# A change to a kernel

A Trainium2 kernel in raw Bass for eight cores. Each change is traced through the code before it is run; then its result is given, and at the end why.

## The inputs

From the reference program:

~~~python
D_MODEL = 1024
BATCH = 16
SEQ = 2048
DEPTH = 2
N_META = 16
BLOCK = 128
PAD_FRONT = BLOCK - N_META
ATT_HEADS = 8
ATT_KV_HEADS = 2
ATT_HEAD_DIM = 64
ATT_WIDTH = ATT_HEADS * ATT_HEAD_DIM
ATT_KV_WIDTH = ATT_KV_HEADS * ATT_HEAD_DIM
WINDOW = 128
N_BUCKETS = 32
MAX_EXACT = N_BUCKETS // 2
MAX_DISTANCE = 128
RET_HEADS = 4
RET_HEAD_DIM = 128
RET_WIDTH = RET_HEADS * RET_HEAD_DIM
ROT_BASE = 10000.0
CONV_WIDTH = 512
CONV_K = 3
N_BRANCH = 3
BRANCH_WIDTH = 512
SPLITS = (ATT_WIDTH, ATT_KV_WIDTH, ATT_KV_WIDTH, ATT_WIDTH,
          RET_WIDTH, RET_WIDTH, RET_WIDTH, RET_WIDTH,
          CONV_WIDTH, CONV_WIDTH, CONV_WIDTH, CONV_WIDTH,
          N_BRANCH * D_MODEL)
PROJ_WIDTH = 8448
RMS_EPS = 1e-6
GN_EPS = 1e-6
NEG_INF = -1e30
kernel_name = "hybrid_gated_swa_retention_shortconv"
def setup_inputs(seed: int = 0) -> dict:
    key = jax.random.key(seed)
    ks = jax.random.split(key, 10)
    f32 = jnp.float32
    x = jax.random.normal(ks[0], (BATCH, SEQ, D_MODEL), f32)
    meta_tokens = jax.random.normal(ks[1], (N_META, D_MODEL), f32)
    rel_bias = 0.1 * jax.random.normal(ks[2], (N_BUCKETS, ATT_HEADS), f32)
    norm_pre = 1.0 + 0.01 * jax.random.normal(ks[3], (DEPTH, D_MODEL), f32)
    w_in = jax.random.normal(ks[4], (DEPTH, D_MODEL, PROJ_WIDTH), f32) * (D_MODEL ** -0.5)
    conv_w = jax.random.normal(ks[5], (DEPTH, CONV_K, CONV_WIDTH), f32) * (CONV_K ** -0.5)
    attn_sinks = 0.5 * jax.random.normal(ks[6], (DEPTH, ATT_HEADS), f32)
    w_branch = jax.random.normal(ks[7], (DEPTH, N_BRANCH, BRANCH_WIDTH, D_MODEL), f32) * (BRANCH_WIDTH ** -0.5)
    w_out = jax.random.normal(ks[8], (DEPTH, D_MODEL, D_MODEL), f32) * (D_MODEL ** -0.5)
    norm_post = 1.0 + 0.01 * jax.random.normal(ks[9], (DEPTH, D_MODEL), f32)
    return {"x": x, "meta_tokens": meta_tokens, "rel_bias": rel_bias, "norm_pre": norm_pre,
            "w_in": w_in, "conv_w": conv_w, "attn_sinks": attn_sinks, "w_branch": w_branch,
            "w_out": w_out, "norm_post": norm_post}
~~~

## The kernel

This version passes the check below. Parts that the changes do not touch are left out, as marked.

~~~python
import math
from contextlib import ExitStack
import numpy as np
import concourse.bass as bass
import concourse.mybir as mybir
from concourse.bass_utils import run_bass_kernel_spmd
F32 = mybir.dt.float32
BF16 = mybir.dt.bfloat16
I32 = mybir.dt.int32
ALU = mybir.AluOpType
AF = mybir.ActivationFunctionType
AX = mybir.AxisListType
D = 1024
NM = 16
NEG = -1.0e30
RMS_EPS = 1e-6
GN_EPS = 1e-6
N_CORES = 8
NB = 4
CW = NB * 128
LG = [math.log1p(-(2.0 ** (-5.0 - h))) for h in range(4)]
G128 = [math.exp(128.0 * g) for g in LG]
GMETA = [math.exp((NM - 128.0) * g) for g in LG]
def t5_bucket_np(d):
    d = np.asarray(d)
    n = np.maximum(d, 0)
    nf = np.maximum(n, 1).astype(np.float32)
    large = 16 + (np.log(nf / np.float32(16)) / np.float32(math.log(128 / 16)) * np.float32(16)).astype(np.int32)
    large = np.minimum(large, 31)
    return np.where(n < 16, n, large)
def bucket_runs():
    bk = t5_bucket_np(np.arange(128))
    runs = []
    d = 16
    while d < 128:
        e = d
        while e + 1 < 128 and bk[e + 1] == bk[d]:
            e += 1
        runs.append((int(bk[d]), d, e))
        d = e + 1
    return runs
# ... lines 42 to 61 left out
def _cols(a, n):
    return list(range(a, a + n))
def weight_tiles():
    out = [("akv", _cols(512, 256))]
    for i in range(2):
        cols = []
        for t in (2 * i, 2 * i + 1):
            cols += _cols(t * 64, 64) + _cols((4 + t) * 64, 64)
        out.append(("aq%d" % i, cols))
    for nm, base in (("rk", 1792), ("rq", 1280), ("ag", 768), ("rg", 2816), ("cc", 3840), ("cx", 4352),
                     ("cg", 4864), ("cb", 3328)):
        for i in range(2):
            out.append(("%s%d" % (nm, i), _cols(base + 256 * i, 256)))
    out.append(("rv", _cols(2304, 512)))
    for d in range(8):
        cols = []
        for g in range(3):
            cols += _cols(5376 + g * 1024 + d * 128, 128)
        out.append(("m%d" % d, cols))
    return out
def tile_plan():
    plan = {}
    off = 0
    for nm, cols in weight_tiles():
        plan[nm] = (8, len(cols), off)
        off += 8 * 128 * len(cols)
    for d in range(8):
        plan["b%d" % d] = (12, 128, off)
# ... lines 90 to 99 left out
        for nm, cols in weight_tiles():
# ... lines 101 to 108 left out
            t = w_out[l][:, h * 512:(h + 1) * 512].reshape(8, 128, n)
            out[l, off:off + 8 * 128 * n] = t.transpose(1, 0, 2).ravel()
    return out
class Chunk:
    def __init__(self, i, l, s, k, meta, full):
        self.i, self.l, self.s, self.k, self.meta, self.full = i, l, s, k, meta, full
        self.W = NM if meta else CW
        self.nb = 1 if meta else NB
        self.T = NM if meta else 128
def make_chunks(nseq, nck, depth):
    metas, reals = [], []
    i = 0
    for l in range(depth):
        metas.append(Chunk(i, l, None, -1, True, l < depth - 1))
        i += 1
        for s in range(nseq):
            for k in range(nck):
                c = Chunk(i, l, s, k, False, True)
                c.prev = metas[l] if k == 0 else reals[-1]
                c.r = len(reals)
                reals.append(c)
                i += 1
    return metas, reals
G_ORDER = (2, 0, 1)
P1 = ([("k", 0), ("v", 0)] + [("q", t) for t in range(4)] + [("rk", t) for t in range(4)]
      + [("rv", b) for b in range(NB)] + [("rq", t) for t in range(4)])
GATES = ([("ag", t) for t in range(4)] + [("rg", t) for t in range(4)]
         + [("cg", t) for t in range(4)] + [("cb", t) for t in range(4)]
         + [(n, t) for t in range(4) for n in ("cc", "cx")])
LAG = {'xl': 18.06,
       'nsq': 6.0,
       'nrs': 5.99,
       'nmul': 2.6,
       'nstep': 3.76,
       'nT': 0.24,
# ... lines 144 to 150 left out
       'ms2': 0.2,
       'zrs': 0.25,
       'rstep': 0.2,
       'zrstep': 0.2,
       'sk': 0.5,
       'zf': 1.95,
       'zstep': 0.72,
       'za': 0.1,
# ... lines 159 to 177 left out
RSQRT = 8
S_AT = [-0.58, 3.65, 6.51, 12.54, 17.84, 23.61, 33.74, 39.04]
KV_AT = [1.18, 6.25, 24.69, 25.17]
RS_AT = [2.5, 5.0, 8.0, 10.08]
RFIN_AT = [-0.32, 2.32, 3.64, 8.61]
FIRST = {'S': [15.76, 18.29, 20.99, 23.5, 26.0, 31.0, 35.16, 35.65],
# ... lines 184 to 187 left out
def tile_of(nm, t):
    if nm in ("k", "v"):
# ... lines 190 to 200 left out
    return "%s%d" % (nm, t // 2)
def spread(a, b, first=0.0, last=1.0):
    n = len(a)
    at = [(i, 0, j) for j, i in enumerate(range(n))]
    at += [(n * (first + (last - first) * (j + 0.5) / len(b)), 1, j) for j in range(len(b))]
    return [(a if w == 0 else b)[j] for _, w, j in sorted(at)]
def period_units(cur, old):
# ... lines 208 to 221 left out
def groups_of(unit):
    return 0.5 if unit[1] == "br" else 1.0
def make_order(metas, reals):
    jobs = []
    tiles = []
    uses = {}
    starts = [0.0]
    def put(pos, kind, c, a=None):
        jobs.append((pos, len(jobs), kind, c, a))
    def norm(c, p, lead, q, step):
        for b in range(c.nb):
            put(p + b * 0.01, "xl", c, b)
            put(p + lead + b, "nsq", c, b)
        for k in range(RSQRT + 1):
            put(q - LAG["nrs"] + k * LAG["rstep"], "nrs", c, k)
        for b in range(c.nb):
            put(q + b * step - LAG["nmul"], "nmul", c, b)
            put(q + b * step, "nT", c, b)
            put(q + b * step + .1, "hTe", c, b)
    def project(p, nm, t, c):
        if nm in ("rq", "q", "ag", "rg", "cg", "cb", "m") and not c.full:
            return False
        if nm == "v":
            put(p, "pv", c)
# ... lines 246 to 250 left out
        else:
# ... lines 252 to 272 left out
            elif nm == "m":
                put(p + .1, "tme", c, t)
        return True
    def merge(p, nm, t, c):
        if nm == "br":
# ... lines 278 to 280 left out
            if g == G_ORDER[1]:
                put(p + LAG["ms1"], "ms1", c, d)
            if g == G_ORDER[2]:
                put(p + LAG["ms2"], "ms2", c, d)
        else:
            b, h = t
            put(p, "o", c, t)
            put(p + .1, "ze", c, t)
            put(p + .2, "zq", c, t)
            if h == 1 and (b % 2 == 1 or b == c.nb - 1):
                bs = [b - 1, b] if b % 2 else [b]
                for j, e in enumerate(bs):
                    put(p - LAG["xrl"] + .1 * j, "xrl", c, e)
                for k in range(RSQRT + 1):
                    put(p + LAG["zrs"] + k * LAG["zrstep"], "zrs", c, (bs[0], k))
                for j, e in enumerate(bs):
                    for f in range(2):
                        q = p + LAG["zf"] + LAG["zstep"] * (2 * j + f)
                        put(q, "zf", c, (e, f))
                        put(q + LAG["za"], "za", c, (e, f))
                    put(p + LAG["xst"] + j, "xst", c, e)
    for i in range(len(reals) + 1):
        cur = reals[i] if i < len(reals) else None
        old = reals[i - 1] if i else None
        units = period_units(cur, old)
        base = starts[-1]
        starts.append(base + sum(groups_of(x) for x in units))
        if cur is not None:
            lead = [metas[cur.l]] if cur.s == 0 and cur.k == 0 else []
# ... lines 310 to 325 left out
        at = {}
        after = base
        for w, nm, t, c in units:
# ... lines 329 to 333 left out
            key = (c.r, tile_of(nm, t))
            if key not in uses:
                uses[key] = [p - .6, p]
                tiles.append((c.l, c.r) + key[1:])
            for e in grp:
                q = p - .5 if e.meta else p
                if w == "P" or nm == "m":
                    project(q, nm, t, e)
                elif e.full:
                    if not (nm == "o" and t[0] >= e.nb):
                        merge(q, nm, t, e)
            uses[key][1] = p + .05
        if cur is None:
            continue
        for c in lead + [cur]:
# ... lines 349 to 352 left out
            for j in range(2 * c.nb):
# ... lines 354 to 369 left out
                if g == 1:
                    q = max(p + LAG["yaT"], at[("ag", 3)] + 2.0) + .01 * b
                    put(q, "yaT", c, b)
                    put(q + .1, "yag", c, b)
        for c in lead + [cur]:
# ... lines 375 to 393 left out
            if c.full:
                z += LAG["rvs"]
                for k in range(RSQRT + 1):
                    put(z + k * LAG["rstep"], "rvs", c, k)
                z += RSQRT * LAG["rstep"]
                for b in range(c.nb):
                    q = max(z + LAG["rfin"] + RFIN_AT[b], at[("rg", 3)] + 1.6 + .01 * b)
                    put(q, "rfin", c, b)
                    put(q + LAG["yrT"], "yrT", c, b)
                    put(q + LAG["yrT"] + .1, "yrg", c, b)
        for t in range(4):
            put(at[("cx", t)] - .2, "hal", cur, t)
        if i + 1 < len(reals):
            new = reals[i + 1]
            put(at[("rq", 3)] + 1.0, "rtl", new)
            q = at[("m", (7, G_ORDER[2]))] + LAG["nT"] if old is not None else starts[-1] - 12.0
            if new.s == 0 and new.k == 0:
                put(q - LAG["xl"] - 2.0, "gpl", metas[new.l])
                put(q - 7, "gps", metas[new.l])
                norm(metas[new.l], q - LAG["xl"] - .1, 5.0, q - 4, 0.0)
            norm(new, q - LAG["xl"], LAG["nsq"], q, LAG["nstep"])
    return jobs, tiles, uses, starts
def last_state(c, reals, b):
    return (not c.meta) and b == c.nb - 1 and (c.r + 1 == len(reals) or reals[c.r + 1].k == 0)
class Slots:
    def __init__(self, order, place, n, spans):
        self.of, self.last = {}, {}
        free = [-1] * n
        ended = [None] * n
        count = [0] * n
        for x, (kind, c, a) in enumerate(order):
            if kind not in spans:
                continue
            for sub, end in enumerate(spans[kind](c, a)):
                e = place[end]
                s = min(range(n), key=lambda k: free[k])
                if free[s] >= x:
                    held = [(ended[k], free[k] - x) for k in range(n)]
# ... lines 432 to 436 left out
    def __init__(self, e, own=None):
        self.e = e
        self.past = {}
        self.own = own
        self.n = 0
    def wait_ge(self, sem, v):
        if v > self.past.get(sem.name, 0):
            self.past[sem.name] = v
            self.e.wait_ge(sem, v)
    def tick(self):
        self.n += 1
        return self.own, 1
    def now(self):
        return self.own, self.n
RING_KB = 40
BIAS_BEHIND = 4
LEAD = [0.0, []]
N_WSEM = 16
def build_program(nseq=2, nblk=16, depth=2):
    nc = bass.Bass("TRN2", target_bir_lowering=False)
    SL = nblk * 128
    nck = nblk // NB
    plan, total = tile_plan()
    def din(name, shape):
        return nc.dram_tensor(name, list(shape), F32, kind="ExternalInput").ap()
# ... lines 462 to 465 left out
    wp_h = nc.dram_tensor("w_packed", [depth, total], F32, kind="ExternalInput")
# ... lines 467 to 472 left out
    out_d = nc.dram_tensor("out", [nseq, SL, D], F32, kind="ExternalOutput").ap()
    wb_h = nc.dram_tensor("w_bf16", [depth, total], BF16)
    xs_d = nc.dram_tensor("xs", [max(depth - 1, 1), nseq, SL, D], F32).ap()
    xm_d = nc.dram_tensor("xm", [max(depth - 1, 1), NM, D], F32).ap()
    G_h = nc.dram_tensor("Gscr", [8, 384], F32)
    metas, reals = make_chunks(nseq, nck, depth)
    jobs, tiles, uses, starts = make_order(metas, reals)
    ring = RING_KB * 512
    w_off, w_free = {}, {}
# ... lines 482 to 484 left out
    for t, (l, r, nm) in enumerate(tiles):
        kc, n, _ = plan[nm]
        if head + kc * n > ring:
            head = 0
        lo, hi = head, head + kc * n
        head = hi
        over = [x for x in held if x[0] < hi and lo < x[1]]
        rest = [(max(x[0], hi), x[1], x[2]) for x in over if x[1] > hi]
        rest += [(x[0], lo, x[2]) for x in over if x[0] < lo]
        held = [x for x in held if x not in over] + rest + [(lo, hi, t)]
        w_off[t] = lo
        w_free[t] = sorted(x[2] for x in over)
        ready = max([uses[(tiles[x][1], tiles[x][2])][1] for x in w_free[t]] + [-44.5])
        pos_w = max(pos_w, ready)
        if pos_w + LEAD[0] > uses[(r, nm)][0]:
            raise RuntimeError("tile %s of chunk %d comes late: %.1f, used at %.1f" % (nm, r, pos_w, uses[(r, nm)][0]))
        LEAD[1].append(uses[(r, nm)][0] - pos_w)
        first = r % (nseq * nck) == 0 and l == 0
        jobs.append((pos_w + .01, len(jobs), "w", None, t))
        if t == BIAS_BEHIND:
            jobs.append((pos_w + .01, len(jobs), "bld", None, None))
        if first:
            jobs.append((uses[(r, nm)][0] - 2.5, len(jobs), "ws", None, t))
    names = [nm for nm, _ in weight_tiles()] + ["b%d" % d for d in range(8)] + ["o0", "o1"]
    cast = [(l, nm) for l in range(1, depth) for nm in names]
    per = nseq * nck
    for j, (l, nm) in enumerate(cast):
        lo, hi = starts[(l - 1) * per + 2], starts[l * per - 1]
        jobs.append((lo + (hi - lo) * (j % len(names)) / len(names), len(jobs), "bg", None, j))
    jobs.sort(key=lambda x: (x[0], x[1]))
    order = [(k, c, a) for _, _, k, c, a in jobs]
    rank, place = {}, {}
    many = {}
# ... lines 518 to 522 left out
    def ends(c, kind, a):
        return (kind, c.i, a)
# ... lines 525 to 527 left out
    def pj_span(c, a):
        nm, t = a
        k = pj_end[nm]
        return [ends(c, k, a if k in whole else (None if nm == "k" else t))]
    bank = Slots(order, place, 8, {
# ... lines 533 to 546 left out
        "br": lambda c, a: [ends(c, "mixe", a)],
        "o": lambda c, a: [ends(c, "zq", a)],
    })
    NF, NK, NX = 11, 15, 5
# ... lines 551 to 575 left out
    with es:
        def sb(shape, dt, name):
            return es.enter_context(nc.sbuf_tensor(name, list(shape), dt))
        def sem(name):
            return es.enter_context(nc.semaphore(name))
# ... lines 581 to 591 left out
        d_rot, d_gp, d_gq = sem("d_rot"), sem("d_gp"), sem("d_gq")
        d_rel, d_sink, d_cf, d_rotm, d_ident, d_L, d_bias, d_flip = (
            sem(n) for n in ("d_rel", "d_sink", "d_cf", "d_rotm", "d_ident", "d_L", "d_bias", "d_flip"))
        d_conv = sem("d_conv")
        ps = [es.enter_context(nc.psum_tensor("ps%d" % k, [128, 512], F32)) for k in range(8)]
# ... lines 597 to 599 left out
        bias = sb([128, 8, 256], BF16, "bias")
        sink = sb([128, depth * 8], F32, "sink")
        nsink = sb([128, depth * 8], F32, "nsink")
        wcv = sb([128, depth, 3, 4], F32, "wcv")
# ... lines 604 to 626 left out
        hb = [sb([128, D], BF16, "h%d" % k) for k in range(2)]
        junk = sb([128, D], BF16, "junk")
        fb = [sb([128, 512], F32, "f%d" % k) for k in range(NF)]
        kb = [sb([128, 512], BF16, "k%d" % k) for k in range(NK)]
        kmb = [sb([128, NM], BF16, "km%d" % k) for k in range(6)]
        Y = sb([128, 512], F32, "Y")
# ... lines 633 to 635 left out
        Lr, rbT = gpost[0:8, 512:896], gpost[0:8, 896:928]
        nst = [sb([128, 24], F32, "nst%d" % k) for k in range(2)]
        ast = [sb([128, 32], F32, "ast%d" % k) for k in range(5)]
        bst = [sb([128, 24], F32, "bst%d" % k) for k in range(2)]
        rst = [sb([128, 112], F32, "rst%d" % k) for k in range(2)]
        zst = [sb([128, 24], F32, "zst%d" % k) for k in range(2)]
        a_of = Slots(order, place, 5, {"sm": lambda c, a: [ends(c, "yae", a)]})
        n_of = Slots(order, place, 2, {"nsq": lambda c, a: [ends(c, "nmul", c.nb - 1)] if a == 0 else []})
        r_of = Slots(order, place, 2, {"bn": lambda c, a: [ends(c, "rfin", c.nb - 1)] if a == 0 else []})
        z_of = Slots(order, place, 2, {
            "zq": lambda c, a: [ends(c, "zf", (min(a[0] + 1, c.nb - 1), 1))] if a[1] == 0 and a[0] % 2 == 0 else []})
        def at(kind, c, a=None):
            return done[kind], rank[(kind, c.i if c is not None else -1, a)]
        def gone(slot):
            end = slot[1]
            return (done[end[0]], rank[end]) if end is not None else (done["nT"], 0)
        def x_gone(slot):
            s, end, n = slot
            if end is None:
                return done["nmul"], 0
            if end[0] == "xst":
                return d_xs[s], 16 * x_stores[end]
            return done[end[0]], rank[end]
# ... lines 659 to 668 left out
        def x_here(kind, c, a):
            s, n = x_loads[(kind, c.i, a)]
            return d_x[s], 16 * n
        def stored(c, b):
            s, _ = x_loads[("xrl", c.i, b)]
            return d_xs[s], 16 * x_stores[("xst", c.i, b)]
        by_key = {(c.l, c.s, c.k): c for c in metas + reals}
        last_use = {}
        for (kind, c, a) in order:
            if kind == "pj":
                last_use[((c.r if not c.meta else c.l * per), tile_of(*a))] = (kind, c, a)
            elif kind in ("pv", "prv"):
                last_use[((c.r if not c.meta else c.l * per), "akv" if kind == "pv" else "rv")] = (kind, c, a)
            elif kind in ("br", "o"):
                last_use[((c.r if not c.meta else c.l * per), tile_of(kind, a))] = (kind, c, a)
        tile_no = {(r, nm): t for t, (l, r, nm) in enumerate(tiles)}
        st_of = {}
        for t, (l, r, nm) in enumerate(tiles):
            if l == 0 and r == 0:
                st_of[(l, nm)] = len(st_of)
        cast_no = {x: j for j, x in enumerate(cast)}
        by_queue = {}
        n_queue = [0, 0]
        for n, (l, r, nm) in enumerate(tiles):
# ... lines 693 to 695 left out
        def w_there(n):
            q, j = by_queue[n]
            return (d_wc, d_w)[q][j % N_WSEM], 16 * (j // N_WSEM + 1)
        def w_here(c, nm, t=None):
            return w_there(tile_no[(c.r if not c.meta else c.l * per, tile_of(nm, t))])
        def w_view(c, nm, t=None):
            name = tile_of(nm, t)
            n = tile_no[(c.r if not c.meta else c.l * per, name)]
            kc, w, _ = plan[name]
            return wr[:, w_off[n]:w_off[n] + kc * w].rearrange("p (a b) -> p a b", a=kc)
        def buf(c, n):
            return small[n] if c.meta else big[n]
        def gate_of(c, a):
            s = (km_of if c.meta else k_of).of[("tme", c.i, a, 0)]
            return (kmb if c.meta else kb)[s[0]], s
        def hT_of(c):
            return hTm if c.meta else hT[c.r % 2]
        def k_blocks(c, b):
            if c.meta:
                return 0, NM, [(0, NM, Vxm, 0)], 128
            vx = Vx[c.r % 2]
            if c.k == 0 and b == 0:
                return 128 - NM, 128 + NM, [(0, NM, vx, 0), (NM, 128, vx, 1)], 128 - NM
            return b * 128, 256, [(0, 128, vx, b), (128, 128, vx, b + 1)], 0
        def state_of(c, b):
            if b > 0:
                s = yb_of.of[("Ybe", c.i, b - 1, 0)][0]
                return Yb[s], at("Ybe", c, b - 1)
            p = c.prev
            if p.meta:
                return Ybm, at("Ybe", p, 0)
            s = yb_of.of[("Ybe", p.i, p.nb - 1, 0)][0]
            return Yb[s], at("Ybe", p, p.nb - 1)
        def rows_of(c, b):
            return slice((c.k * NB + b) * 128, (c.k * NB + b + 1) * 128)
        def tensor_program(e):
            pe = Turn(e)
            pe.wait_ge(d_ident, 16)
            for kind, c, a in order:
# ... lines 735 to 741 left out
                elif kind == "nT":
# ... lines 743 to 745 left out
                    hh = hb[h_of.of[("nmul", c.i, a, 0)][0]]
                    pe.wait_ge(*at("nmul", c, a))
                    pe.wait_ge(*gone(slot))
                    for k in range(8):
# ... lines 750 to 891 left out
                elif kind == "rO":
# ... lines 893 to 904 left out
                    for h in range(4):
                        sl = slice(h * 128, (h + 1) * 128)
                        ins = e.matmul(ps[slot[0]][0:r, sl], lhsT=it[0:r, h * 128:h * 128 + r], rhs=vv[0:r, a, sl],
                                       start=True, stop=not cross)
                        if cross:
                            ins = e.matmul(ps[slot[0]][0:r, sl], lhsT=qq[:, h, a * 128:a * 128 + r], rhs=yb[:, sl],
                                           start=False, stop=True)
                    ins.then_inc(done["rO"], 1)
                elif kind == "yrT":
# ... lines 914 to 946 left out
                    pe.wait_ge(*at("ms2", c, 7))
                    pe.wait_ge(*w_here(c, "o", a))
                    pe.wait_ge(*gone(slot))
                    for k in range(8):
                        ins = e.matmul(ps[slot[0]][0:r, :], lhsT=x[:, k, b * 128:b * 128 + r], rhs=w[:, k, :],
                                       start=(k == 0), stop=(k == 7))
                    ins.then_inc(done["o"], 1)
        def scalar_program(e):
            act = Turn(e, chain["act"])
            for kind, c, a in order:
                if kind == "bTe":
                    slot = bank.of[("bT", -1, a, 0)]
                    act.wait_ge(*at("bT", None, a))
                    e.copy(out=bias[:, 2 * a:2 * a + 2, :].rearrange("p a b -> p (a b)"), in_=ps[slot[0]][:, :]
                           ).then_inc(done["bTe"], 1)
                elif kind == "nsq":
                    r = c.T
                    x = xb[x_of.of[("xl", c.i, a, 0)][0]]
                    s = n_of.of[("nsq", c.i, 0, 0)]
                    act.wait_ge(*x_here("xl", c, a))
                    act.wait_ge(*gone(s))
                    act.wait_ge(done["nsq"], rank[("nsq", c.i, a)] - 1)
                    e.activation(out=junk[0:r, :], in_=x[0:r, :], func=AF.Square,
                                 accum_out=nst[s[0]][0:r, a:a + 1]).then_inc(done["nsq"], 1)
                elif kind == "hTe":
                    r = c.T
# ... lines 973 to 1042 left out
                elif kind == "ex":
# ... lines 1044 to 1051 left out
                    for j in range(4):
                        ins = e.activation(out=pp[p[0]][0:r, j, 0:nk], in_=sf[j // 2][0:r, j % 2, 0:nk], func=AF.Exp,
                                           scale=-1.0, bias=st[0:r, 20 + j:21 + j])
                    ins.then_inc(done["ex"], 1)
                    act.wait_ge(*at("sk", c, a))
                    e.activation(out=st[0:r, 8:12], in_=st[0:r, 4:8], func=AF.Exp).then_inc(done["se"], 1)
                elif kind == "pte":
                    b, g = a
# ... lines 1060 to 1064 left out
                    act.wait_ge(*gone(t))
                    if c.meta or len(kbs) == 2 and kbs[0][1] == NM:
                        for i, (o, n, _, _) in enumerate(kbs):
                            src = ps[slot[0]].bitcast(BF16).rearrange("p (j i q) -> p j i q", j=4, i=2)[0:n, :, i, 0:r]
# ... lines 1069 to 1099 left out
                    slot = bank.of[("o", c.i, a, 0)]
                    f = f_of.of[(kind, c.i, a, 0)]
                    act.wait_ge(*at("o", c, a))
                    act.wait_ge(*gone(f))
                    e.copy(out=fb[f[0]][0:r, :], in_=ps[slot[0]][0:r, :]).then_inc(done["ze"], 1)
                elif kind == "zq":
                    b, h = a
                    r = c.T
                    slot = bank.of[("o", c.i, a, 0)]
                    s = z_of.of[("zq", c.i, (b - b % 2, 0), 0)]
                    act.wait_ge(*at("o", c, a))
                    act.wait_ge(*at("ze", c, a))
                    act.wait_ge(*gone(s))
                    q = 2 * (b % 2) + h
                    e.activation(out=ps[slot[0]][0:r, :], in_=ps[slot[0]][0:r, :], func=AF.Square,
                                 accum_out=zst[s[0]][0:r, q:q + 1]).then_inc(done["zq"], 1)
        def vector_program(e):
            v = Turn(e, chain["dve"])
            def rsqrt_step(k, dst, src, tmp):
                if k == 0:
                    return e.tensor_single_scalar(out=tmp.bitcast(I32), in_=src.bitcast(I32), scalar=1,
                                                  op=ALU.arith_shift_right)
                if k == 1:
                    return e.tensor_scalar(out=dst.bitcast(I32), in0=tmp.bitcast(I32), scalar1=-1.0,
                                           scalar2=1597463007.0, op0=ALU.mult, op1=ALU.add)
                if k % 3 == 2:
                    return e.tensor_tensor(out=tmp, in0=dst, in1=dst, op=ALU.mult)
                if k % 3 == 0:
                    return e.scalar_tensor_tensor(out=tmp, in0=tmp, scalar=-0.5, in1=src, op0=ALU.mult, op1=ALU.mult)
                return e.scalar_tensor_tensor(out=dst, in0=tmp, scalar=1.5, in1=dst, op0=ALU.add, op1=ALU.mult)
            v.wait_ge(d_sink, 16)
            e.tensor_scalar(out=nsink[:], in0=sink[:], scalar1=-1.0, scalar2=None, op0=ALU.mult).then_inc(*v.tick())
            e.memset(Lr, NEG).then_inc(*v.tick())
            e.memset(um[:], 0.0).then_inc(*v.tick())
# ... lines 1134 to 1145 left out
            for kind, c, a in order:
                if kind == "gps":
                    v.wait_ge(d_gp, 16 * (c.l + 1))
                    e.tensor_scalar(out=gpre[:], in0=gpre[:], scalar1=32.0, scalar2=None, op0=ALU.mult
                                    ).then_inc(done["gps"], 1)
                elif kind == "gqs":
                    v.wait_ge(d_gq, 16 * (c.l + 1))
                    e.tensor_scalar(out=gpost[:], in0=gpost[:], scalar1=32.0, scalar2=None, op0=ALU.mult
                                    ).then_inc(done["gqs"], 1)
                elif kind == "nrs":
                    r, nb = c.T, c.nb
                    st = nst[n_of.of[("nsq", c.i, 0, 0)][0]]
                    if a == 0:
                        v.wait_ge(*at("nsq", c, nb - 1))
                        ins = e.tensor_scalar(out=st[0:r, 4:4 + nb], in0=st[0:r, 0:nb], scalar1=1024.0 * RMS_EPS,
                                              scalar2=None, op0=ALU.add)
                    else:
                        v.wait_ge(*at("nrs", c, a - 1))
                        ins = rsqrt_step(a - 1, st[0:r, 8:8 + nb], st[0:r, 4:4 + nb], st[0:r, 12:12 + nb])
                    ins.then_inc(done["nrs"], 1)
                elif kind == "nmul":
                    r = c.T
                    x = xb[x_of.of[("xl", c.i, a, 0)][0]]
                    st = nst[n_of.of[("nsq", c.i, 0, 0)][0]]
                    hh = h_of.of[(kind, c.i, a, 0)]
                    v.wait_ge(*at("nrs", c, RSQRT))
                    v.wait_ge(*at("gps", metas[c.l]))
                    v.wait_ge(*gone(hh))
                    e.scalar_tensor_tensor(out=hb[hh[0]][0:r, :], in0=x[0:r, :], scalar=st[0:r, 8 + a:9 + a],
                                           in1=gpre[0:r, :], op0=ALU.mult, op1=ALU.mult).then_inc(done["nmul"], 1)
                elif kind == "rtA":
                    nm, h = a
                    n = c.W
                    slot = bank.of[("pj", c.i, a, 0)]
                    fa, fx = (f_of.of[(kind, c.i, a, x)] for x in range(2))
                    A, B = fb[fa[0]], fb[fx[0]]
# ... lines 1182 to 1194 left out
                elif kind == "rtB":
# ... lines 1196 to 1199 left out
                    A, B = (fb[f_of.of[("rtA", c.i, a, x)][0]] for x in range(2))
# ... lines 1201 to 1411 left out
                elif kind == "rvs":
# ... lines 1413 to 1421 left out
                    else:
                        v.wait_ge(*at("rvs", c, a - 1))
                        ins = rsqrt_step(a - 1, st[0:r, 48:48 + n], st[0:r, 32:32 + n], st[0:r, 64:64 + n])
                    ins.then_inc(done["rvs"], 1)
                elif kind == "rfin":
# ... lines 1427 to 1429 left out
                    y = k_of.of[(kind, c.i, a, 0)]
                    v.wait_ge(*at("rvs", c, RSQRT))
                    v.wait_ge(*gone(y))
                    for h in range(4):
# ... lines 1434 to 1451 left out
                    k, _ = gate_of(c, a)
                    v.wait_ge(*at("br", c, a))
                    v.wait_ge(*at("tme", c, a))
                    v.wait_ge(*gone(f))
                    e.scalar_tensor_tensor(out=fb[f[0]][:, 0:n], in0=k[:, 0:n], scalar=1.0, in1=ps[slot[0]][:, 0:n],
                                           op0=ALU.add, op1=ALU.mult).then_inc(done["mixe"], 1)
                elif kind == "zrs":
                    r = c.T
                    b, k = a
                    bs = [b] if b + 1 == c.nb else [b, b + 1]
                    nbb = len(bs)
                    st = zst[z_of.of[("zq", c.i, (b, 0), 0)][0]]
                    if k == 0:
                        v.wait_ge(*at("zq", c, (bs[-1], 1)))
                        sv = st[0:r, 0:2 * nbb].rearrange("p (a b) -> p a b", b=2)
                        ins = e.scalar_tensor_tensor(out=st[0:r, 4:4 + nbb].unsqueeze(2), in0=sv[:, :, 0:1],
                                                     scalar=16.0 * 1024.0 * RMS_EPS, in1=sv[:, :, 1:2],
                                                     op0=ALU.add, op1=ALU.add)
                    else:
                        v.wait_ge(*at("zrs", c, (b, k - 1)))
                        ins = rsqrt_step(k - 1, st[0:r, 8:8 + nbb], st[0:r, 4:4 + nbb], st[0:r, 12:12 + nbb])
                    ins.then_inc(done["zrs"], 1)
                elif kind == "zf":
                    b, h = a
                    r = c.T
                    z = fb[f_of.of[("ze", c.i, a, 0)][0]]
                    st = zst[z_of.of[("zq", c.i, (b - b % 2, 0), 0)][0]]
                    v.wait_ge(*at("zrs", c, (b - b % 2, RSQRT)))
                    v.wait_ge(*at("ze", c, a))
                    v.wait_ge(*at("gqs", metas[c.l]))
                    e.scalar_tensor_tensor(out=z[0:r, :], in0=z[0:r, :], scalar=st[0:r, 8 + b % 2:9 + b % 2],
                                           in1=gpost[0:r, h * 512:(h + 1) * 512], op0=ALU.mult, op1=ALU.mult
                                           ).then_inc(done["zf"], 1)
        def pool_program(e):
            pl = Turn(e, chain["pool"])
            e.dma_start(out=ident[:], in_=id_d[:, 0:128]).then_inc(d_ident, 16)
            e.dma_start(out=flip, in_=id_d[:, 128:256]).then_inc(d_flip, 16)
            for kind, c, a in order:
                if kind == "w":
                    l, r_, nm = tiles[a]
                    if not (l == 0 and r_ == 0):
                        continue
                    kc, n, off = plan[nm]
                    pl.wait_ge(*x_here("xl", reals[0], NB - 1))
                    for x in w_free[a]:
                        lk, lc, la = last_use[(tiles[x][1], tiles[x][2])]
                        pl.wait_ge(*at(lk, lc, la))
                        if tiles[x][0] == 0 and tiles[x][1] == 0:
                            j = st_of[(0, tiles[x][2])]
# ... lines 1501 to 1541 left out
                elif kind == "rtB":
# ... lines 1543 to 1546 left out
                    A, B = (fb[f_of.of[("rtA", c.i, a, x)][0]] for x in range(2))
# ... lines 1548 to 1580 left out
                elif kind == "ms1":
                    n = c.W
                    A, B = (fb[f_of.of[("mixe", c.i, (a, g), 0)][0]] for g in G_ORDER[:2])
                    pl.wait_ge(*at("mixe", c, (a, G_ORDER[1])))
                    e.tensor_tensor(out=A[:, 0:n], in0=A[:, 0:n], in1=B[:, 0:n], op=ALU.add).then_inc(done["ms1"], 1)
                elif kind == "ms2":
                    n = c.W
                    A, B = (fb[f_of.of[("mixe", c.i, (a, g), 0)][0]] for g in (G_ORDER[0], G_ORDER[2]))
# ... lines 1589 to 1596 left out
                elif kind == "za":
# ... lines 1598 to 1601 left out
                    hs = slice(h * 512, (h + 1) * 512)
                    pl.wait_ge(*at("zf", c, a))
                    pl.wait_ge(*x_here("xrl", c, b))
                    e.tensor_tensor(out=x[0:r, hs], in0=z[0:r, :], in1=x[0:r, hs], op=ALU.add).then_inc(done["za"], 1)
        def sync_program(e):
            sp = Turn(e)
            e.dma_start(out=rbT, in_=relb_d.rearrange("b h -> h b")).then_inc(d_rel, 16)
            e.dma_start(out=sink[:], in_=sinks_d.rearrange("l h -> (l h)").rearrange("(o n) -> o n", o=1)
                        .broadcast_to([128, depth * 8])).then_inc(d_sink, 16)
            for kind, c, a in order:
                if kind == "once":
# ... lines 1613 to 1615 left out
                elif kind == "Lst":
                    sp.wait_ge(*at("row", None))
                    e.dma_start(out=bass.AP(G_h, 0, [[384, 8], [1, 384]]), in_=Lr).then_inc(d_L, 16)
                elif kind == "gpl":
                    if c.l:
                        sp.wait_ge(*at("nmul", reals[c.l * per - 1], NB - 1))
                    e.dma_start(out=gpre[:], in_=npre_d[c.l:c.l + 1, :].broadcast_to([128, D])).then_inc(d_gp, 16)
                elif kind == "gql":
                    if c.l == 0:
                        sp.wait_ge(d_L, 16)
                    else:
                        sp.wait_ge(*at("zf", reals[c.l * per - 1], (NB - 1, 1)))
                    e.dma_start(out=gpost[:], in_=npost_d[c.l:c.l + 1, :].broadcast_to([128, D])).then_inc(d_gq, 16)
                elif kind == "rtl":
                    if c.r:
                        sp.wait_ge(*at("rtA", reals[c.r - 1], ("rq", 3)))
                    p0 = NM + c.k * CW
                    e.dma_start(out=rot[:], in_=rot_d[:, :, p0:p0 + CW]).then_inc(d_rot, 16)
                elif kind in ("xl", "xrl"):
                    s = x_of.of[(kind, c.i, a, 0)]
                    r = c.T
                    sp.wait_ge(*x_gone(s))
                    if c.l == 0:
                        src = meta_d if c.meta else x_d[c.s, rows_of(c, a), :]
                    else:
                        src = xm_d[c.l - 1] if c.meta else xs_d[c.l - 1, c.s, rows_of(c, a), :]
                        sp.wait_ge(*stored(by_key[(c.l - 1, c.s, c.k)], a))
                    e.dma_start(out=xb[s[0]][0:r, :], in_=src).then_inc(d_x[s[0]], 16)
                elif kind == "xst":
# ... lines 1645 to 1648 left out
                    else:
                        dst = xm_d[c.l] if c.meta else xs_d[c.l, c.s, rows_of(c, a), :]
                    sp.wait_ge(*at("za", c, (a, 1)))
                    e.dma_start(out=dst, in_=xb[s][0:r, :]).then_inc(d_xs[s], 16)
                elif kind == "w":
                    l, r_, nm = tiles[a]
                    if l == 0 and r_ == 0:
                        continue
                    kc, n, off = plan[nm]
                    for x in w_free[a]:
                        lk, lc, la = last_use[(tiles[x][1], tiles[x][2])]
                        sp.wait_ge(*at(lk, lc, la))
                        if tiles[x][0] == 0 and tiles[x][1] == 0:
                            j = st_of[(0, tiles[x][2])]
                            sp.wait_ge(d_ws[j % N_WSEM], 16 * (j // N_WSEM + 1))
                    if l == 0:
                        j = st_of[(0, nm)]
                        sp.wait_ge(d_ws[j % N_WSEM], 16 * (j // N_WSEM + 1))
                    else:
                        j = cast_no[(l, nm)]
                        sp.wait_ge(d_bg[j % 4], 16 * (j // 4 + 1))
                    e.dma_start(out=wr[:, w_off[a]:w_off[a] + kc * n],
                                in_=bass.AP(wb_h, l * total + off, [[kc * n, 128], [1, kc * n]])
                                ).then_inc(w_there(a)[0], 16)
                elif kind == "ws":
                    l, r_, nm = tiles[a]
                    kc, n, off = plan[nm]
                    j = st_of[(0, nm)]
                    sp.wait_ge(*w_there(a))
                    if j >= N_WSEM:
                        sp.wait_ge(d_ws[j % N_WSEM], 16 * (j // N_WSEM))
                    e.dma_start(out=bass.AP(wb_h, l * total + off, [[kc * n, 128], [1, kc * n]]),
                                in_=wr[:, w_off[a]:w_off[a] + kc * n]).then_inc(d_ws[j % N_WSEM], 16)
            for s in range(NX):
                sp.wait_ge(d_xs[s], 16 * x_last[s])
            for j in range(min(N_WSEM, len(st_of))):
                sp.wait_ge(d_ws[j], 16 * ((len(st_of) - 1 - j) // N_WSEM + 1))
        LEFT[0] = nc.sbuf_bytes_remaining
        with nc.allow_non_contiguous_dma(reason="small constant loads"):
# ... lines 1688 to 1695 left out
LEFT = [0]
_CACHE = {}
def _get_program(key):
    if key not in _CACHE:
        _CACHE[key] = build_program(*key)
    return _CACHE[key]
def kernel(x, meta_tokens, rel_bias, norm_pre, w_in, conv_w, attn_sinks, w_branch, w_out, norm_post):
    x = np.ascontiguousarray(np.asarray(x, dtype=np.float32))
    B, SL, _ = x.shape
# ... lines 1705 to 1719 left out
    for c in range(N_CORES):
        m = dict(shared)
        m["x"] = x[c * nseq:(c + 1) * nseq]
        in_maps.append(m)
    res = run_bass_kernel_spmd(nc, in_maps, core_ids=list(range(N_CORES)))
    return np.concatenate([np.asarray(r["out"]) for r in res.results], axis=0).astype(np.float32)
~~~

## The check

Each version is built for the chip and then run in the instruction-level simulator with its race detector on. The run must end, and the outputs must be finite and agree with the reference within bounds. A version can fail by a data race, a semaphore race, a deadlock, NaN or inf, wrong values, a read of memory that it has not written, or a refusal by the build. The simulator fills memory that was never written with NaN and refuses most reads of bytes that still belong to an earlier tile.

## Change 1, to the kernel above

~~~diff
--- before.py
+++ after.py
@@ -115,6 +115,7 @@
         self.W = NM if meta else CW
         self.nb = 1 if meta else NB
         self.T = NM if meta else 128
+        self.r, self.last = -1, False
 def make_chunks(nseq, nck, depth):
     metas, reals = [], []
     i = 0
@@ -128,6 +129,7 @@
                 c.r = len(reals)
                 reals.append(c)
                 i += 1
+    reals[-1].last = True
     return metas, reals
 G_ORDER = (2, 0, 1)
 P1 = ([("k", 0), ("v", 0)] + [("q", t) for t in range(4)] + [("rk", t) for t in range(4)]
@@ -232,8 +234,12 @@
         for b in range(c.nb):
             put(p + b * 0.01, "xl", c, b)
             put(p + lead + b, "nsq", c, b)
-        for k in range(RSQRT + 1):
-            put(q - LAG["nrs"] + k * LAG["rstep"], "nrs", c, k)
+        for lo, hi in norm_parts(c):
+            for k in range(RSQRT + 1):
+                if lo:
+                    put(q - LAG["nmul"] + .1 + k * step / 4.5, "nrs", c, (lo, k))
+                else:
+                    put(q - LAG["nrs"] + k * LAG["rstep"], "nrs", c, (lo, k))
         for b in range(c.nb):
             put(q + b * step - LAG["nmul"], "nmul", c, b)
             put(q + b * step, "nT", c, b)
@@ -287,8 +293,8 @@
             put(p, "o", c, t)
             put(p + .1, "ze", c, t)
             put(p + .2, "zq", c, t)
-            if h == 1 and (b % 2 == 1 or b == c.nb - 1):
-                bs = [b - 1, b] if b % 2 else [b]
+            bs = out_part(c, b)
+            if h == 1 and b == bs[-1]:
                 for j, e in enumerate(bs):
                     put(p - LAG["xrl"] + .1 * j, "xrl", c, e)
                 for k in range(RSQRT + 1):
@@ -413,6 +419,12 @@
                 norm(metas[new.l], q - LAG["xl"] - .1, 5.0, q - 4, 0.0)
             norm(new, q - LAG["xl"], LAG["nsq"], q, LAG["nstep"])
     return jobs, tiles, uses, starts
+def norm_parts(c):
+    return [(0, 2), (2, 4)] if c.r == 0 and not c.meta else [(0, c.nb)]
+def out_part(c, b):
+    if c.last:
+        return [b]
+    return [x for x in (b - b % 2, b - b % 2 + 1) if x < c.nb]
 def last_state(c, reals, b):
     return (not c.meta) and b == c.nb - 1 and (c.r + 1 == len(reals) or reals[c.r + 1].k == 0)
 class Slots:
@@ -449,7 +461,8 @@
     def now(self):
         return self.own, self.n
 RING_KB = 40
-BIAS_BEHIND = 4
+BIAS_BEHIND = 5
+LATE_STORES = 7
 LEAD = [0.0, []]
 N_WSEM = 16
 def build_program(nseq=2, nblk=16, depth=2):
@@ -504,7 +517,8 @@
         if t == BIAS_BEHIND:
             jobs.append((pos_w + .01, len(jobs), "bld", None, None))
         if first:
-            jobs.append((uses[(r, nm)][0] - 2.5, len(jobs), "ws", None, t))
+            use = uses[(r, nm)]
+            jobs.append((use[1] + .1 if t < LATE_STORES else use[0] - 2.5, len(jobs), "ws", None, t))
     names = [nm for nm, _ in weight_tiles()] + ["b%d" % d for d in range(8)] + ["o0", "o1"]
     cast = [(l, nm) for l in range(1, depth) for nm in names]
     per = nseq * nck
@@ -643,7 +657,7 @@
         n_of = Slots(order, place, 2, {"nsq": lambda c, a: [ends(c, "nmul", c.nb - 1)] if a == 0 else []})
         r_of = Slots(order, place, 2, {"bn": lambda c, a: [ends(c, "rfin", c.nb - 1)] if a == 0 else []})
         z_of = Slots(order, place, 2, {
-            "zq": lambda c, a: [ends(c, "zf", (min(a[0] + 1, c.nb - 1), 1))] if a[1] == 0 and a[0] % 2 == 0 else []})
+            "zq": lambda c, a: [ends(c, "zf", (out_part(c, a[0])[-1], 1))] if a == (out_part(c, a[0])[0], 0) else []})
         def at(kind, c, a=None):
             return done[kind], rank[(kind, c.i if c is not None else -1, a)]
         def gone(slot):
@@ -953,6 +967,8 @@
                     ins.then_inc(done["o"], 1)
         def scalar_program(e):
             act = Turn(e, chain["act"])
+            act.wait_ge(d_sink, 16)
+            e.activation(out=junk[0:1, 0:1], in_=sink[0:1, 0:1], func=AF.Square)
             for kind, c, a in order:
                 if kind == "bTe":
                     slot = bank.of[("bT", -1, a, 0)]
@@ -1106,11 +1122,12 @@
                     b, h = a
                     r = c.T
                     slot = bank.of[("o", c.i, a, 0)]
-                    s = z_of.of[("zq", c.i, (b - b % 2, 0), 0)]
+                    b0 = out_part(c, b)[0]
+                    s = z_of.of[("zq", c.i, (b0, 0), 0)]
                     act.wait_ge(*at("o", c, a))
                     act.wait_ge(*at("ze", c, a))
                     act.wait_ge(*gone(s))
-                    q = 2 * (b % 2) + h
+                    q = 2 * (b - b0) + h
                     e.activation(out=ps[slot[0]][0:r, :], in_=ps[slot[0]][0:r, :], func=AF.Square,
                                  accum_out=zst[s[0]][0:r, q:q + 1]).then_inc(done["zq"], 1)
         def vector_program(e):
@@ -1153,22 +1170,25 @@
                     e.tensor_scalar(out=gpost[:], in0=gpost[:], scalar1=32.0, scalar2=None, op0=ALU.mult
                                     ).then_inc(done["gqs"], 1)
                 elif kind == "nrs":
-                    r, nb = c.T, c.nb
+                    r = c.T
+                    lo, k = a
+                    hi = dict(norm_parts(c))[lo]
                     st = nst[n_of.of[("nsq", c.i, 0, 0)][0]]
-                    if a == 0:
-                        v.wait_ge(*at("nsq", c, nb - 1))
-                        ins = e.tensor_scalar(out=st[0:r, 4:4 + nb], in0=st[0:r, 0:nb], scalar1=1024.0 * RMS_EPS,
+                    if k == 0:
+                        v.wait_ge(*at("nsq", c, hi - 1))
+                        ins = e.tensor_scalar(out=st[0:r, 4 + lo:4 + hi], in0=st[0:r, lo:hi], scalar1=1024.0 * RMS_EPS,
                                               scalar2=None, op0=ALU.add)
                     else:
-                        v.wait_ge(*at("nrs", c, a - 1))
-                        ins = rsqrt_step(a - 1, st[0:r, 8:8 + nb], st[0:r, 4:4 + nb], st[0:r, 12:12 + nb])
+                        v.wait_ge(*at("nrs", c, (lo, k - 1)))
+                        ins = rsqrt_step(k - 1, st[0:r, 8 + lo:8 + hi], st[0:r, 4 + lo:4 + hi],
+                                         st[0:r, 12 + lo:12 + hi])
                     ins.then_inc(done["nrs"], 1)
                 elif kind == "nmul":
                     r = c.T
                     x = xb[x_of.of[("xl", c.i, a, 0)][0]]
                     st = nst[n_of.of[("nsq", c.i, 0, 0)][0]]
                     hh = h_of.of[(kind, c.i, a, 0)]
-                    v.wait_ge(*at("nrs", c, RSQRT))
+                    v.wait_ge(*at("nrs", c, (max(lo for lo, hi in norm_parts(c) if lo <= a), RSQRT)))
                     v.wait_ge(*at("gps", metas[c.l]))
                     v.wait_ge(*gone(hh))
                     e.scalar_tensor_tensor(out=hb[hh[0]][0:r, :], in0=x[0:r, :], scalar=st[0:r, 8 + a:9 + a],
@@ -1458,7 +1478,7 @@
                 elif kind == "zrs":
                     r = c.T
                     b, k = a
-                    bs = [b] if b + 1 == c.nb else [b, b + 1]
+                    bs = out_part(c, b)
                     nbb = len(bs)
                     st = zst[z_of.of[("zq", c.i, (b, 0), 0)][0]]
                     if k == 0:
@@ -1475,11 +1495,12 @@
                     b, h = a
                     r = c.T
                     z = fb[f_of.of[("ze", c.i, a, 0)][0]]
-                    st = zst[z_of.of[("zq", c.i, (b - b % 2, 0), 0)][0]]
-                    v.wait_ge(*at("zrs", c, (b - b % 2, RSQRT)))
+                    b0 = out_part(c, b)[0]
+                    st = zst[z_of.of[("zq", c.i, (b0, 0), 0)][0]]
+                    v.wait_ge(*at("zrs", c, (b0, RSQRT)))
                     v.wait_ge(*at("ze", c, a))
                     v.wait_ge(*at("gqs", metas[c.l]))
-                    e.scalar_tensor_tensor(out=z[0:r, :], in0=z[0:r, :], scalar=st[0:r, 8 + b % 2:9 + b % 2],
+                    e.scalar_tensor_tensor(out=z[0:r, :], in0=z[0:r, :], scalar=st[0:r, 8 + b - b0:9 + b - b0],
                                            in1=gpost[0:r, h * 512:(h + 1) * 512], op0=ALU.mult, op1=ALU.mult
                                            ).then_inc(done["zf"], 1)
         def pool_program(e):
@@ -1675,6 +1696,9 @@
                     kc, n, off = plan[nm]
                     j = st_of[(0, nm)]
                     sp.wait_ge(*w_there(a))
+                    if a < LATE_STORES:
+                        lk, lc, la = last_use[(r_, nm)]
+                        sp.wait_ge(*at(lk, lc, la))
                     if j >= N_WSEM:
                         sp.wait_ge(d_ws[j % N_WSEM], 16 * (j // N_WSEM))
                     e.dma_start(out=bass.AP(wb_h, l * total + off, [[kc * n, 128], [1, kc * n]]),
~~~

### Trace

**Step 1. The hunks.**
- `Chunk.__init__`, `make_chunks`: `r = -1`, `last = False`; the final real chunk gets `last = True`.
- `norm`: the `nrs` jobs are keyed `(lo, k)`, in two parts for real chunk 0.
- `merge`: `zrs` and the tail jobs are grouped by `out_part`.
- `norm_parts`, `out_part`: new helpers.
- `BIAS_BEHIND` 4 to 5; `LATE_STORES = 7`.
- `ws` jobs: tiles 0 to 6 are stored after their last use.
- `z_of`: spans follow `out_part`.
- `scalar_program`: a wait on `d_sink` and an activation from `sink[0:1,0:1]` to `junk[0:1,0:1]`, with no increment.
- `zq`, `zrs`, `zf`: `zst` columns count from `b0`.
- `nrs`: column ranges `lo:hi`; `nmul`: its wait is on `(lo, RSQRT)`.
- SP `ws`: a wait on the last use.

**Step 2. Chunk fields.** Metas keep `r = -1`; reals overwrite `r`. `norm_parts` tests `c.r == 0 and not c.meta`, so only one chunk is split. Every other chunk gives `(0, nb)`, the old ranges. Nothing undefined is read.

**Step 3. Split statistics.** Chunk 0, first part: k=0 waits for `nsq` of block 1, reads `st[0:2]` and writes `st[4:6]`. The later steps use 8:10, 4:6 and 12:14. The second part waits for block 3 and uses 6:8, 10:12 and 14:16. Can block 3's `accum_out` collide with the first part? It writes column 3; the first part reads 0 and 1. `nmul` for a=0,1 selects lo=0, for a=2,3 lo=2, and waits on `(lo, RSQRT)`. Each step waits for its predecessor through `at("nrs", c, (lo, k - 1))`. Data flow closes.

**Step 4. Vector order for the split.** With `step = LAG["nstep"] = 3.76`, part two's last step falls at q - 2.5 + 8*3.76/4.5 = q + 4.18. `nmul` of block 2 falls at q + 7.52 - 2.6 = q + 4.92, after it. Part one ends at q - 5.99 + 8 `rstep`, and the first `nmul` is at q - 2.6. The call for chunk 0 itself is in lines left out, so its step is not visible; any step above about 0.45 keeps the order.

**Step 5. Late stores and the ring.** The ring is 40*512 = 20480 elements per partition. In the `P1` order, if the tiles follow the naming of `weight_tiles`, akv, aq0, aq1, rk0, rk1 take 10240, rv 4096, and rq0, rq1, ag0 reach 20480. Tile 9 wraps onto tile 0. Its pool load is placed at `uses[...][1]` + .01, while tile 0's store is placed at + .1. Can that lock? Pool and SP are separate queues: pool waits on `d_ws`, SP's store waits on a PE projection already placed earlier. SP's jobs before that store depend on earlier places, and no printed one needs a pool job behind tile 9's load. No cycle shows. `tile_of` is partly left out, so the exact tile numbering is read from the names.

**Step 6. Could a late store's `w_there` be met by a newer load on the same semaphore?** Loads 0 and 16 share `d_wc[0]`. Load 9 first waits `d_ws[0] >= 16`, which follows the store's wait on load 0. Load 16 overlaps tile 6 at offset 14336 and so waits for its store also; stores 0 to 6 have passed their waits by then. On the store side, j=16 waits for `16 * 1` on `d_ws[0]`, and store 0 is earlier in SP order. The increments stay separated.

**Step 7. Late store against overwriting.** The store reads `wr`; the overwriting load still contains `pl.wait_ge(d_ws[j % N_WSEM], ...)`. The read is therefore complete before the overwrite. `last_use[(r_, nm)]` with `r_ = 0` is a key already filled for chunk 0 and for its meta (`c.l * per` = 0).

**Step 8. Output groups.** For the last chunk `out_part` gives `[b]`; `zq` writes columns 0 and 1, `zrs` reads 0:2, writes 4, 8 and 12, and `zf` reads 8. Slots: block b holds one of two from `zq(b,0)` until `zf(b,1)`, about 1 + 1.95 + 0.72 = 3.67 groups later when its two halves are adjacent; block b+2 begins about 4 later. Two slots suffice, and `gone(s)` orders the reuse. For other chunks (0,1), (2,3) and the meta's (0) match the old groups.

**Step 9. `BIAS_BEHIND`.** `bld` moves one load later in the queue. Its handler is left out; consumers that wait on a semaphore are not weakened by this.

**Step 10. The added activation.** Its read is covered: `act.wait_ge(d_sink, 16)` follows the broadcast load of all 128 partitions. Its operands, fp32 SBUF in and bf16 SBUF out, are legal on ScalarE. The remaining operand is the write to `junk[0:1, 0:1]`. The next writer of that byte range is the first `nsq`, `out=junk[0:r, :]`. What orders the two writes?
- `x_here` is a DMA of x and has no dependence on the activation.
- `gone(s)` for a fresh slot returns `(done["nT"], 0)`, so `Turn.wait_ge` emits nothing.
- `rank - 1` for the first `nsq` is 0 if ranks count from 1, as their use as semaphore targets implies; again nothing is emitted.

The activation has no `then_inc`, so no wait can name its completion. An `nsq` cannot learn of it through a prior ACT instruction unless that one increments and is waited for, or is an explicit drain; neither is printed before the first `nsq`.

**Step 11. Does queue order on ScalarE close it?** The Trainium skill's PSUM page calls the ScalarE queue strict FIFO, which is issue order. Its ScalarE page says back-to-back ACTIVATEs overlap by about 93 ns, so issue order does not state that the earlier write has landed. The kernel itself orders this hazard: `act.wait_ge(done["nsq"], rank[("nsq", c.i, a)] - 1)` makes each `nsq` await the previous one, whose shared buffer is `junk`; the `accum_out` columns differ between blocks. `zq` similarly waits for `ze` on the same engine. The new writer lies outside that chain.

**Step 12. Weighing.** Splits, late stores and output groups close. The one open pair is the unsignalled write of `junk[0:1, 0:1]` and the first `nsq` write of `junk`, on every schedule, at the start of the run. The values would be harmless, since no printed line reads `junk`, but a detector that follows completions should report an unordered write-write pair. The forecast is a data race. Residual doubt is whether the detector accepts same-engine write order on ScalarE.

Verdict before the run: it fails with a data race (chance of passing: 27 in 100).

### Result

The version failed with a data race.

~~~text
RaceCondition: Single-core race (core 0)
WRITE(junk) without proper synchronization with prior op WRITE(junk) which is Activation instruction #1, but this WRITE is only synchronized with Activation instructions through #0.
Prior Instruction I-20608 : ACT Activation out=[dt.bfloat16@junk_set:[[1024, 1], [1, 1]]] in=[dt.float32@sink_set:[[16, 1], [1, 1]], 0, 1, 0] func=ActivationFunctionType.Square 
Current Instruction I-20610 : ACT Activation out=[dt.bfloat16@junk_set:[[1024, 16], [1, 1024]], dt.float32@nst0_set:[[24, 16], [1, 1]]] in=[dt.float32@x0_set:[[1024, 16], [1, 1024]], 0, 1, 0] func=ActivationFunctionType.Square  update:S[s_nsq]++1
~~~

## Trying a fix

Step 10 found this fault. The message's prior op, I-20608 (Activation #1), writes `junk` from `sink`; I-20610 is the first `nsq`, synchronized only through #0. The added activation needs its own increment, awaited on ScalarE before anything else writes `junk`.

~~~diff
--- before.py
+++ after.py
@@ -608,4 +608,5 @@
             sem(n) for n in ("d_rel", "d_sink", "d_cf", "d_rotm", "d_ident", "d_L", "d_bias", "d_flip"))
         d_conv = sem("d_conv")
+        act_first = sem("act_first")
         ps = [es.enter_context(nc.psum_tensor("ps%d" % k, [128, 512], F32)) for k in range(8)]
         cf = sb([128, 528], F32, "cf")
@@ -969,5 +970,6 @@
             act = Turn(e, chain["act"])
             act.wait_ge(d_sink, 16)
-            e.activation(out=junk[0:1, 0:1], in_=sink[0:1, 0:1], func=AF.Square)
+            e.activation(out=junk[0:1, 0:1], in_=sink[0:1, 0:1], func=AF.Square).then_inc(act_first, 1)
+            act.wait_ge(act_first, 1)
             for kind, c, a in order:
                 if kind == "bTe":
~~~

The activation now raises `act_first` on completion, and ScalarE waits for 1 before its job loop, so every `nsq` write of `junk` follows it. The separate semaphore leaves the counts of `chain["act"]` and `done` unchanged, costs one semaphore, and cannot lock, since its increment precedes its wait. The remaining risk is a second fault in the late stores or the split statistics, which the early race could have hidden; their printed waits close. Chance of passing: 84 in 100.

The patched version passed the check.

The pass confirms that ordering the two writes was enough, with the whole change kept; it was not run on a chip. The patch cures the fault by adding order. Its wait also holds ScalarE jobs that never touch `junk`; writing to bytes of its own would hold fewer. The forecast's "their printed waits close" goes too far: the pool wait for late stores is left out.

## Why change 1 failed

The rule that decides the case comes from the message: issue order on ScalarE is not accepted as order between two writes of the same bytes, so before the later one ScalarE must have made an explicit drain or have waited for a count that covers the earlier one: the earlier one's own increment, or that of an instruction that completes after it.

Before the change the printed writers of `junk` were the `nsq` activations, and their wait at rank minus one chained them.

A chip would likely not be harmed: no printed line reads `junk`, so either write order gives the same result. That was not run.

The trace in hindsight. The forecast before the run was right. Step 10 decided it, with step 11 correctly refusing queue order as a close. The result settles step 12's doubt: same-engine write order on ScalarE is not accepted.

Step 8 is false in "about 1 + 1.95 + 0.72 = 3.67 groups later": that runs from `o`, and `zq` is put at `p + .2`, leaving 3.47; two slots still suffice.

Steps 4, 5, 6, 7 and 9 rest partly on left-out lines; the line `pl.wait_ge(d_ws[j % N_WSEM], ...)` that step 7 quotes is not printed, only its `sp` counterpart is. The patched version keeps every other hunk, so its pass bears out in the simulator that the splits, late stores and output groups of steps 3 to 9 close, though it tests none of them alone.

To carry over. When a change adds an instruction that writes a shared scratch buffer in SBUF, check that the next writer of those bytes comes after a wait that covers that instruction, through its own increment or that of one that completes after it, or on the same engine after such a wait or an explicit drain, even if nothing reads the buffer.
